# A change to a kernel

A Trainium2 kernel in raw Bass. Each change is traced through the code before it is run; then its result is given, and at the end why.

## The inputs

From the reference program:

~~~python
D_MODEL = 2048
BATCH = 1
SEQ = 256
DEPTH = 2
N_A = DEPTH // 2
N_B = DEPTH - N_A
CHUNK = 128
D_A = D_MODEL
G_A = 16
GD_A = D_A // G_A
N_HEADS = 16
HEAD_DIM = 128
D_B = N_HEADS * HEAD_DIM
BLOCK_Q = 128
D_FF = 5632
CONV_W = 3
EPS = 1e-6
kernel_name = "yoco_gmlp_stickbreaking_hybrid"
_drawn_inputs = setup_inputs
def setup_inputs(seed: int = 0) -> dict:
    key = jax.random.key(seed)
    ks = jax.random.split(key, 24)
    f32 = jnp.float32
    def nrm(k, shape, scale):
        return jax.random.normal(k, shape, f32) * scale
    def gain(k, shape):
        return 1.0 + 0.02 * jax.random.normal(k, shape, f32)
    return {
        "x": jax.random.normal(ks[0], (BATCH, SEQ, D_MODEL), f32),
        "pre_mix_g": gain(ks[1], (DEPTH, D_MODEL)),
        "post_mix_g": gain(ks[2], (DEPTH, D_MODEL)),
        "pre_ffn_g": gain(ks[3], (DEPTH, D_MODEL)),
        "post_ffn_g": gain(ks[4], (DEPTH, D_MODEL)),
        "a_w_in": nrm(ks[5], (N_A, D_MODEL, 2 * D_A), D_MODEL ** -0.5),
        "a_v_norm_g": gain(ks[6], (N_A, D_A)),
        "a_w_spatial": nrm(ks[7], (N_A, G_A, CHUNK, CHUNK), CHUNK ** -0.5),
        "a_b_spatial": gain(ks[8], (N_A, G_A, CHUNK)),
        "a_w_out": nrm(ks[9], (N_A, D_A, D_MODEL), D_A ** -0.5),
        "kv_norm_g": gain(ks[10], (D_MODEL,)),
        "w_k": nrm(ks[11], (D_MODEL, D_B), D_MODEL ** -0.5),
        "w_v": nrm(ks[12], (D_MODEL, D_B), D_MODEL ** -0.5),
        "b_w_q": nrm(ks[13], (N_B, D_MODEL, D_B), D_MODEL ** -0.5),
        "b_w_o": nrm(ks[14], (N_B, D_B, D_MODEL), D_B ** -0.5),
        "ffn_w_up": nrm(ks[15], (DEPTH, D_MODEL, 2 * D_FF), D_MODEL ** -0.5),
        "ffn_conv_w": nrm(ks[16], (DEPTH, CONV_W, 2 * D_FF), CONV_W ** -0.5),
        "ffn_conv_b": nrm(ks[17], (DEPTH, 2 * D_FF), 0.02),
        "ffn_w_down": nrm(ks[18], (DEPTH, D_FF, D_MODEL), D_FF ** -0.5),
    }
def setup_inputs(seed=0):
    import zlib
    import numpy as np
    out = dict(_drawn_inputs(seed))
    spreads = {}
    factors = {'post_ffn_g': 3.572, 'a_v_norm_g': 16.501, 'a_b_spatial': 11.111, 'kv_norm_g': 86.701}
    for name, (base, spread) in spreads.items():
        noise = np.random.default_rng([zlib.crc32(name.encode()), seed]).standard_normal(out[name].shape)
        drawn = base * np.exp(spread * noise) if base else spread * noise
        out[name] = __import__('jax').numpy.asarray(drawn.astype(out[name].dtype))
    for name, factor in factors.items():
        out[name] = (out[name] * factor).astype(out[name].dtype)
    return out
~~~

## The kernel

This version passes the check below. Parts that the changes do not touch are left out, as marked.

~~~python
from contextlib import ExitStack
import concourse.bass as bass
from concourse import mybir
ALU = mybir.AluOpType
ACT = mybir.ActivationFunctionType
AX = mybir.AxisListType
F32 = mybir.dt.float32
F32R = mybir.dt.float32r
P = 128
BLK = 512
UK = 2
RING = 4
EPS = 1e-6
HI, LO = 0, 1
# ... lines 15 to 17 left out
        self.w, self.starts, self.step, self.pairs = w, starts, step, pairs
        self.units = w.shape[0] // (UK * P)
        self.first = before.end if before else 0
        self.block0 = before.block_end if before else 0
        self.end = self.first + 2 * pairs * self.units
        self.block_end = self.block0 + 2 * pairs
# ... lines 24 to 27 left out
def build_trunk(nc, x, pre_mix_g, post_mix_g, pre_ffn_g, post_ffn_g, a_w_in, a_v_norm_g, a_w_spatial,
                a_b_spatial, a_w_out, kv_norm_g, w_k, w_v, b_w_q, b_w_o, ffn_w_up, ffn_conv_w,
                ffn_conv_b, ffn_w_down, out):
    _, T, D = x.shape
    NH = T // P
    KT = D // P
    G = a_w_spatial.shape[1]
    FF = ffn_w_down.shape[1]
    FT = FF // P
    HEADS = w_k.shape[1] // P
    NB = D // BLK
    TB = BLK // P
    FP = FF // BLK
    TAPS = ffn_conv_w.shape[1]
    PAD = TAPS - 1
    ATT = T + P
    STEPS = HEADS // 2
    LAST = NB - 1
    SCALE = float(P) ** -0.5
    assert T == 2 * P and G == KT and HEADS == KT and a_w_spatial.shape[2] == P
    gate_v = Phase(None, a_w_in[0], (D, D + BLK), 2 * BLK, NB // 2)
    gate_u = Phase(gate_v, a_w_in[0], (0, BLK), 2 * BLK, NB // 2)
    a_out = Phase(gate_u, a_w_out[0], (0, BLK), 2 * BLK, NB // 2)
    up0 = Phase(a_out, ffn_w_up[0], (0, FF), BLK, FP)
    down0 = Phase(up0, ffn_w_down[0], (0, BLK), 2 * BLK, NB // 2)
    q_in = Phase(down0, b_w_q[0], (0, BLK), 2 * BLK, NB // 2)
    k_in = Phase(q_in, w_k, (0, BLK), 2 * BLK, NB // 2)
    v_in = Phase(k_in, w_v, (0, BLK), 2 * BLK, NB // 2)
    b_out = Phase(v_in, b_w_o[0], (0, BLK), 2 * BLK, NB // 2)
# ... lines 57 to 59 left out
    UP, DOWN = (up0, up1), (down0, down1)
    NORMED = (a_out, down0, b_out, down1)
# ... lines 62 to 67 left out
    def place(name, shape, dtype, start):
        return nc.alloc_sbuf_tensor_at(name, [shape[0], *shape[1:]], dtype, offset=start)
    def sb(name, shape, dtype=F32):
# ... lines 71 to 73 left out
        return place(name, shape, dtype, region(size))
    KB = 1024
    h = sb("h", [P, NH, D])
    raw = sb("raw", [P, RING, UK, BLK])
    w_hi = sb("w_hi", [P, RING, UK, BLK], F32R)
# ... lines 79 to 85 stand in the diff
    att_exp = place("att_exp", [P, 2, ATT], F32, x_at + 27 * KB)
    arena = region(FT * 2 * T * 4)
    u_t = place("u_t", [P, KT, T], F32, arena)
    v_nat = place("v_nat", [P, NH, G, P], F32, arena + 16 * KB)
    mix_parts = place("mix_parts", [P, KT, 2, T], F32R, arena + 32 * KB)
    ws_t = place("ws_t", [P, G, P], F32, arena + 64 * KB)
# ... lines 92 to 99 left out
    g_parts = place("g_parts", [P, FT, 2, T], F32R, arena)
    val = place("val", [P, NH, D], F32, arena)
    q_t = place("q_t", [P, HEADS, T], F32, arena + 16 * KB)
    k_t = place("k_t", [P, HEADS, T], F32, arena + 32 * KB)
    kv_parts = place("kv_parts", [P, KT, 2, T], F32R, arena + 48 * KB)
    kv_raw = place("kv_raw", [P, KT, 2, T], F32, arena + 48 * KB)
    o_parts = place("o_parts", [P, KT, 2, T], F32R, arena + 16 * KB)
# ... lines 107 to 120 left out
    diag = place("diag", [P, NH, P], F32, conv_at)
    junk = place("junk", [P, NH, BLK], F32, silu_at)
    ident = sb("ident", [P, P])
    ones_r = sb("ones_r", [P, P], F32R)
    later = sb("later", [P, P], F32R)
    ones = sb("ones", [P, P])
    row_scale = sb("row_scale", [P, T])
    mask = sb("mask", [P, P])
    NGAIN = 5 * KT
    gains = sb("gains", [P, NGAIN])
# ... lines 131 to 142 left out
    PRE_GAIN = (0, 2 * KT, KT, 3 * KT)
    KV_GAIN = 4 * KT
    KV_NORM = 2
    with ExitStack() as ctx:
        ps = ctx.enter_context(nc.psum_tensor("ps", [P, 8, BLK], F32))
        def sem(name):
            return ctx.enter_context(nc.semaphore(name))
        x_loaded = [sem(f"x_loaded{c}") for c in range(NB)]
# ... lines 151 to 169 left out
        unit_hi = sem("unit_hi")
        unit_split = sem("unit_split")
        unit_used = sem("unit_used")
        evacuated = sem("evacuated")
# ... lines 174 to 180 left out
        group_ready = sem("group_ready")
# ... lines 182 to 185 left out
        h_new = [sem(f"h_new{half}") for half in range(NH)]
# ... lines 187 to 189 left out
        diag_ready = sem("diag_ready")
        row_spread = sem("row_spread")
        row_ready = sem("row_ready")
        combined = sem("combined")
        x_turned = sem("x_turned")
        x_hi_ready = sem("x_hi_ready")
        x_ready = sem("x_ready")
        kv_kept = sem("kv_kept")
# ... lines 198 to 203 left out
        g_ready = sem("g_ready")
# ... lines 205 to 210 left out
        summed = sem("summed")
        weighted = sem("weighted")
        o_hi_ready = sem("o_hi_ready")
# ... lines 214 to 227 stand in the diff
        WEIGHTED = [28, 28, 29, 29, 31, 31, 34, 34]
        OUT_SLOT = [32, 32, 33, 33, 35, 35, 38, 38]
        def weighted_bank(j):
            return 4 + j % 4
        def kv_tiles(b):
            return range(KT * (b - 1) // (NB - 1), KT * b // (NB - 1))
# ... lines 234 to 238 left out
        def _(sp):
            def load_stream(c):
                sp.dma_start(h[:, :, c * BLK:(c + 1) * BLK], x[0, :, c * BLK:(c + 1) * BLK].rearrange(
                    "(a p) d -> p a d", p=P)).then_inc(x_loaded[c], 16)
            def load_pair(ph, i, fresh=False):
                for hb in range(2):
                    for u in range(ph.units):
# ... lines 246 to 248 left out
                        if not (fresh and k < RING):
                            sp.wait_ge(unit_split, i * (2 * ph.units) + (ph.first + k - RING + 1))
# ... lines 251 to 265 left out
        def _(pool):
# ... lines 267 to 311 left out
            for s, ph in enumerate(NORMED):
                if s == 2:
                    for j in range(STEPS):
                        pool.wait_ge(weights_ready, j + 1)
                        for c in (0, T):
                            heads = att[:, 2 * j:2 * j + 2, c:c + P]
                            last = pool.affine_select(out=heads, in_=heads, compare_op=ALU.is_gt, fill=0.0, base=0,
# ... lines 319 to 330 left out
        def _(act):
            def units(base, a, b):
                for k in range(a, b):
                    slot = k % RING
                    if isinstance(base, int):
                        act.wait_ge(raw_loaded[slot], 16 * ((base + k) // RING + 1))
                    else:
                        act.wait_ge(raw_loaded[slot], base_loads[0] + 16 * (k // RING + 1))
                    if not isinstance(base, int) or base + k >= RING:
                        act.wait_ge(unit_used, base + (k - RING + 1))
                    act.copy(w_hi[:, slot, :, :], raw[:, slot, :, :]).then_inc(unit_hi, 1)
            base_loads = [None]
            def copy_low(block_no, used, bank, scale=None):
                act.wait_ge(unit_used, used)
                act.wait_ge(evacuated, block_no)
                src = ps[:, bank:bank + TB, T:2 * T]
                ins = act.copy(low[:, :, :], src) if scale is None else act.mul(low[:, :, :], src, scale)
# ... lines 348 to 354 stand in the diff
                    if half == 0:
# ... lines 356 to 362 stand in the diff
                    for half in range(NH):
                        act.wait_ge(h_new[half], NB * (t - 1) + c + 1)
                    act.wait_ge(squared, NH * NB * t)
                else:
                    act.wait_ge(x_loaded[c], 16)
                if t + c:
                    act.wait_ge(pre_squared, NB * t + c)
                for half in range(NH):
                    last = act.activation(junk[:, half, :], h[:, half, c * BLK:(c + 1) * BLK], ACT.Square,
                                          accum_out=stream_sq[:, half, c:c + 1])
                last.then_inc(pre_squared, 1)
            def x_high(t, tiles):
                for k in tiles:
                    act.wait_ge(x_turned, KT * t + k + 1)
# ... lines 377 to 389 stand in the diff
                          ).then_inc(mix_gains_loaded, 16)
            act.preload_act_table_set("gelu_apprx_tanh_and_others")
            act.dma_start(gain_rows[2 * KT:4 * KT, :], pre_ffn_g.rearrange("l (k p) -> (l k) p", p=P)
# ... lines 393 to 407 stand in the diff
            x_high(0, range(2, TB))
            units(0, 1, 2)
            square_stream(0, 0)
            x_high(0, range(TB, 2 * TB))
            units(0, 2, 3)
            square_stream(0, 1)
            x_high(0, range(2 * TB, 3 * TB))
            units(0, 3, RING + 2)
            x_high(0, range(3 * TB, KT))
            square_stream(0, 2)
            square_stream(0, 3)
            units(0, RING + 2, gate_v.units)
# ... lines 420 to 429 stand in the diff
                act.wait_ge(combined, b + 1)
                tiles = u_t[:, b * TB:(b + 1) * TB, :]
                act.activation(tiles, tiles, ACT.Gelu_apprx_tanh).then_inc(u_ready, 1)
            U = gate_v.units
# ... lines 434 to 472 left out
            for b in range(1, NB):
                units(a_out.unit(b), 0, RING)
                square(0, b - 1)
                units(a_out.unit(b), RING, U)
# ... lines 477 to 483 stand in the diff
                act.wait_ge(conv_step, 3 * ff_block + 3)
                if not isinstance(j, int) or j:
                    act.wait_ge(gated, j)
                act.activation(silu[:, :, :], conv[:, :, :], ACT.Silu).then_inc(silu_ready, 1)
            def ffn_high(layer, i):
                act.wait_ge(gated, i + layer * FP + 1)
                act.copy(g_parts[:, bass.ds(i * TB, TB), HI, :], conv[:, :, :]).then_inc(g_hi_ready, 1)
# ... lines 491 to 526 left out
            for ph in (q_in, k_in):
                for b in range(NB):
# ... lines 529 to 531 left out
                    done, bank = ph.block0 + b - 1, column_bank((b + 1) % 2)
                    scaled = (ph is q_in) or b == 0
                    copy_low(done, ph.unit(b), bank, SCALE if scaled else None)
                    units(ph.unit(b), RING, RING + 2)
                    if ph is q_in:
                        kv_high(kv_tiles(b))
# ... lines 538 to 546 stand in the diff
                act.wait_ge(scored, j + 1)
                if j:
                    act.wait_ge(att_dve, 4 * (j - 1) + 3)
                act.activation(att_log[:, :, :], ps[:, 4:6, 0:ATT], ACT.Abs).then_inc(att_act, 1)
                act.wait_ge(att_act, 4 * j + 1)
                act.activation(att_log[:, :, :], att_log[:, :, :], ACT.Exp, scale=-1.0).then_inc(att_act, 1)
                act.wait_ge(att_act, 4 * j + 2)
                act.activation(att_log[:, :, :], att_log[:, :, :], ACT.Ln, bias=1.0).then_inc(att_act, 1)
            def att_split(j):
# ... lines 556 to 558 left out
                act.copy(sp_hi[:, :, :], att_sp[:, :, :]).then_inc(att_act, 1)
# ... lines 560 to 593 left out
        def _(dve):
            def units(base, a, b):
                for k in range(a, b):
                    slot = k % RING
                    dve.wait_ge(unit_hi, base + (k + 1))
                    dve.tensor_tensor(w_lo[:, slot, :, :], raw[:, slot, :, :], w_hi[:, slot, :, :].bitcast(F32),
                                      ALU.subtract).then_inc(unit_split, 1)
# ... lines 601 to 605 left out
            def add_low(to, low_no, bank, scale=None):
                dve.wait_ge(low_copied, low_no)
                src = ps[:, bank:bank + TB, 0:T]
                if scale is None:
                    dve.tensor_tensor(to, src, low[:, :, :], ALU.add).then_inc(evacuated, 1)
                else:
                    dve.scalar_tensor_tensor(out=to, in0=src, scalar=scale, in1=low[:, :, :],
                                             op0=ALU.mult, op1=ALU.add).then_inc(evacuated, 1)
            def scale_tokens(to, block_no, low_no):
                dve.wait_ge(evacuated, block_no + 1)
                dve.tensor_tensor(to, to, row_scale[:, :].unsqueeze(1).to_broadcast([P, TB, T]), ALU.mult
# ... lines 617 to 626 stand in the diff
                return last
            def begin_post_norm(s):
                dve.wait_ge(squared, NH * (NB * s + LAST))
                link(dve.tensor_reduce(post_sum[:, :], block_sq[:, :, 0:LAST], AX.X, ALU.add))
                link(dve.tensor_scalar(post_base[:, :], post_sum[:, :], 1.0 / D, EPS, ALU.mult, ALU.add))
            def post_norm(s, half):
                dve.wait_ge(squared, NH * (NB * s + LAST) + half + 1)
                dve.tensor_scalar(post_mean[:, half:half + 1], block_sq[:, half, LAST:NB], 1.0 / D,
                                  post_base[:, half:half + 1], ALU.mult, ALU.add).then_inc(post_meaned, 1)
                last = gain_block(s, LAST, (half,))
                if half == 0:
                    link(last)
            def update_stream(s, c, half):
                dve.wait_ge(post_scaled, NH * s + half + 1)
                if half or c < LAST:
                    dve.wait_ge(evacuated, NORMED[s].block_end - 1 + c // LAST)
                hc = h[:, half, c * BLK:(c + 1) * BLK]
                dve.scalar_tensor_tensor(out=hc, in0=mixed[:, c, half, :],
                                         scalar=post_scale[:, half:half + 1], in1=hc,
                                         op0=ALU.mult, op1=ALU.add).then_inc(h_new[half], 1)
# ... lines 647 to 651 left out
            def pre_diagonals(t):
                dve.wait_ge(pre_scaled, t + 1)
                for half in range(NH):
                    last = dve.tensor_scalar(diag[:, half, :], ident[:, :], pre_scale[:, half:half + 1], None, ALU.mult)
# ... lines 656 to 678 stand in the diff
                    c = PRE_GAIN[t] + k
# ... lines 680 to 685 stand in the diff
                    dve.scalar_tensor_tensor(out=kv_parts[:, k, LO, :], in0=kv_raw[:, k, LO, :],
                                             scalar=gains[:, KV_GAIN + k:KV_GAIN + k + 1],
                                             in1=kv_parts[:, k, HI, :].bitcast(F32),
                                             op0=ALU.mult, op1=ALU.subtract).then_inc(kv_ready, 1)
            link(dve.memset(conv_in[:, :, 0:PAD], 0.0))
            dve.wait_ge(gains_turned, 1)
            dve.tensor_copy(gains[:, 0:2 * KT], ps[:, 3, 0:2 * KT]).then_inc(gains_ready, 1)
# ... lines 693 to 773 left out
            def group_low(g2):
                dve.wait_ge(group_hi, g2 + 1)
                dve.tensor_tensor(mix_parts[:, 2 * g2:2 * g2 + 2, LO, :],
                                  gate_place(g2).rearrange("p (g t) -> p g t", g=2),
                                  mix_parts[:, 2 * g2:2 * g2 + 2, HI, :].bitcast(F32), ALU.subtract
                                  ).then_inc(group_ready, 1)
# ... lines 780 to 795 left out
            for b in range(1, NB):
                units(a_out.unit(b), 0, RING)
                gain_block(0, b - 1)
                units(a_out.unit(b), RING, U)
            dve.wait_ge(taps_ready, 1)
# ... lines 801 to 809 stand in the diff
                for m in range(TB):
                    tile = i * TB + (part * FT + m)
                    w = conv_cols[:, layer, tap, bass.ds(tile, 1)]
                    src = conv_in[:, m, tap:tap + T]
# ... lines 814 to 820 left out
            def ffn_block(layer, i, part, base, a, e):
# ... lines 822 to 827 left out
                if part:
                    dve.wait_ge(silu_ready, i + (layer * FP + 1))
# ... lines 830 to 945 left out
            for c in range(NB):
                update_stream(3, c, 0)
            post_norm(3, 1)
            for c in range(NB):
                update_stream(3, c, 1)
# ... lines 951 to 958 stand in the diff
                        slot = k % RING
                        pe.wait_ge(unit_split, i * (2 * ph.units) + (ph.first + k + 1))
                        pe.wait_ge(ready, first_ready + UK * u + UK)
                        if u == 0:
                            pe.wait_ge(evacuated, i * 2 + (ph.block0 + hb - 1))
                            if t is not None and hb:
                                pe.wait_ge(row_ready, t + 1)
                        for m in range(TB):
                            for kk in range(UK):
                                kt = UK * u + kk
                                first, last = kt == 0, kt == KT - 1
                                pe.matmul(ps[:, bank + m, :], w_hi[:, slot, kk, m * P:(m + 1) * P],
                                          src[:, kt, :, :].rearrange("p a t -> p (a t)"), start=first, stop=False,
                                          skip_group_check=True)
# ... lines 973 to 1034 stand in the diff
                if u == 1:
                    turn(t, range(8, 12))
# ... lines 1037 to 1049 stand in the diff
            turn(0, range(0, 4))
            pe.wait_ge(gains_ready, 1)
            tokens_out(gate_v, 0, x_parts, x_ready, lambda u: UK * u + UK, t=0)
            pe.wait_ge(spatial_masked, 1)
            pe.wait_ge(row_ready, 1)
            for g in range(G):
                tr = pe.transpose(ps[:, 4 + g // 4, (g % 4) * P:(g % 4 + 1) * P], ws_nat[:, g, :], ident[:, :])
            tr.then_inc(spatial_turned, 1)
            for hb in range(2):
                tokens_out_block(gate_v, 1, hb, x_parts, x_ready, lambda u: UK * u + UK)
                if hb == 0:
# ... lines 1061 to 1067 left out
                    tr = pe.transpose(ps[:, 6, 0:NGAIN], gain_rows[0:NGAIN, :], ident[0:NGAIN, 0:NGAIN])
                    tr.then_inc(taps_turned, 1)
# ... lines 1070 to 1074 left out
            pe.wait_ge(evacuated, gate_u.block_end - 1)
            for g2 in range(G // 2):
                if g2 == 4:
                    pe.wait_ge(evacuated, gate_u.block_end)
                bank = mixing_bank(g2)
                bias = bias_parts[:, 2 * g2:2 * g2 + 2, :].unsqueeze(2).to_broadcast([2, 2, NH, P])
                pe.matmul(ps[:, bank, :].rearrange("p (g a t) -> p g a t", g=2, a=NH), ones_r[0:2, :], bias,
                          start=True, stop=False, skip_group_check=True)
                for j in range(4):
                    g, chunk = 2 * g2 + j // 2, j % 2
                    mm = pe.matmul(ps[:, bank, j * P:(j + 1) * P], v_nat[:, chunk, g, :], ws_t[:, g, :],
# ... lines 1086 to 1107 stand in the diff
                    pe.wait_ge(combined, NB + 2 * FP + 2 * NB)
                    if j:
                        pe.wait_ge(att_dve, 4 * (j - 1) + 3)
                    for a in range(2):
                        hd = 2 * j + a
                        pe.matmul(ps[:, 4 + a, 0:T], k_t[:, hd, 0:P], q_t[:, hd, :], start=True, stop=True)
                        mm = pe.matmul(ps[:, 4 + a, T:ATT], k_t[:, hd, P:T], q_t[:, hd, P:T], start=True, stop=True)
                    mm.then_inc(scored, 1)
                def sum_later(j):
# ... lines 1117 to 1120 left out
                    for part in (sp_hi, sp_lo):
                        pe.matmul(early, later[:, :], part[:, :, 0:T], start=(part is sp_hi), stop=False,
                                  skip_group_check=True)
                        pe.matmul(early[:, :, P:T], ones_r[:, :], part[:, :, T:ATT], start=False,
                                  stop=(part is sp_lo), skip_group_check=True)
                        mm = pe.matmul(ps[:, 7, 0:T].rearrange("p (a t) -> p a t", a=2), later[:, :],
                                       part[:, :, T:ATT], start=(part is sp_hi), stop=(part is sp_lo),
                                       skip_group_check=True)
                    mm.then_inc(summed, 1)
                def weight_values(j):
                    pe.wait_ge(evacuated, v_in.block0 + j // 2 + 1)
                    pe.wait_ge(att_ready, STEPS)
                    if j >= 4:
                        pe.wait_ge(o_ready, j - 3)
                    bank = weighted_bank(j)
                    for a in range(2):
# ... lines 1137 to 1139 left out
                        mm = pe.matmul(ps[:, bank, a * T + P:(a + 1) * T], val[:, 1, hd * P:(hd + 1) * P],
                                       att[:, hd, T:ATT], start=False, stop=True, skip_group_check=True)
                    mm.then_inc(weighted, 1)
                for n in range(V_UNITS + b_out.units - RING):
                    b, u = n // U, n % U
                    hb = b % 2
                    pe.wait_ge(unit_split, v_in.first + n + 1)
# ... lines 1147 to 1158 stand in the diff
                    j = step_at(n, SCORES)
                    if j is not None:
                        score(j)
# ... lines 1162 to 1171 stand in the diff
def kernel(**inputs):
    import numpy as np
    import concourse.bacc as bacc
# ... lines 1175 to 1185 left out
~~~

## The check

Each version is built for the chip and then run in the instruction-level simulator with its race detector on. The run must end, and the outputs must be finite and agree with the reference within bounds. A version can fail by a data race, a semaphore race, a deadlock, NaN or inf, wrong values, a read of memory that it has not written, or a refusal by the build. The simulator fills memory that was never written with NaN and refuses most reads of bytes that still belong to an earlier tile.

## Change 1, to the kernel above

~~~diff
--- before.py
+++ after.py
@@ -79,7 +79,7 @@
     w_lo = sb("w_lo", [P, RING, UK, BLK], F32R)
     x_at = region(32 * KB)
     x_parts = place("x_parts", [P, KT, 2, T], F32R, x_at)
-    post_gain = place("post_gain", [P, D], F32, x_at)
+    post_gain = place("post_gain", [P, D], F32, x_at + 8 * KB)
     mixed = place("mixed", [P, NB, NH, BLK], F32, x_at + 16 * KB)
     att = place("att", [P, HEADS, ATT], F32, x_at)
     log_beta = place("log_beta", [P, 2, ATT], F32, x_at + 24 * KB)
@@ -214,14 +214,37 @@
         o_ready = sem("o_ready")
         dve_order = sem("dve_order")
         stored = sem("stored")
-        def token_bank(ph, h_):
-            return 2 * h_ + (4 if ph is a_out else 0)
+        def token_bank(ph, h_, half):
+            if ph in NORMED and h_:
+                return (2, 7)[half]
+            return 2 * h_ + half + (4 if ph is a_out else 0)
         def mixing_bank(g2):
             return (g2 + 4) % 8
         def column_bank(h_, flip=0):
             return 4 * ((h_ + flip) % 2)
         def turned(k):
             return ps[:, 4 + k % 4, 0:T]
+        EARLY = 3
+        SPLIT_TILES = UK * EARLY
+        def slot_parts(n):
+            if n < EARLY:
+                return [(UK * n + j, 0) for j in range(UK)]
+            if n < 2 * EARLY:
+                return [(UK * (n - EARLY) + j, 1) for j in range(UK)]
+            return [(n, None)]
+        def slot_place(n, j):
+            bank = ps[:, 4 + n % 3, :]
+            return bank[:, j * P:(j + 1) * P] if n < 2 * EARLY else bank[:, 0:T]
+        def slot_tokens(half):
+            return slice(0, T) if half is None else slice(half * P, (half + 1) * P)
+        def row_bank(t):
+            return 7 if t else 4
+        def x_base(t):
+            return 0 if t == 0 else KT + (KT + SPLIT_TILES) * (t - 1)
+        def x_whole(t, k):
+            return x_base(t) + k + 1 + (SPLIT_TILES if t else 0)
+        def x_slot(t, n):
+            return x_base(t) + (UK * (n + 1) if n < 2 * EARLY else n + 1 + SPLIT_TILES)
         SCORES, SUMS, SOFTPLUS, SPLIT, WEIGHTS = 2, 5, 6, 7, 9
         STREAM_BEFORE = [0, 2, 3, 4]
         V_UNITS = NB * v_in.units
@@ -348,7 +371,6 @@
                 ins.then_inc(low_copied, 1)
             def square(s, b, halves=range(NH)):
                 ph = NORMED[s]
-                bank = token_bank(ph, b % 2)
                 for half in halves:
                     if s + b and half == 0:
                         act.wait_ge(squared, NH * (NB * s + b))
@@ -356,7 +378,7 @@
                         act.wait_ge(half_done, NB * s + b + 1)
                     else:
                         act.wait_ge(unit_used, ph.unit(b + 1))
-                    act.activation(junk[:, half, :], ps[:, bank + half, :], ACT.Square,
+                    act.activation(junk[:, half, :], ps[:, token_bank(ph, b % 2, half), :], ACT.Square,
                                    accum_out=block_sq[:, half, b:b + 1]).then_inc(squared, 1)
             def square_stream(t, c):
                 if t:
@@ -377,13 +399,22 @@
                     c = PRE_GAIN[t] + k
                     act.activation(x_parts[:, k, HI, :], turned(k), ACT.Copy, scale=gains[:, c:c + 1]
                                    ).then_inc(x_hi_ready, 1)
+            def slot_high(t, slots):
+                for n in slots:
+                    act.wait_ge(x_turned, KT * t + n + 1)
+                    for j, (k, half) in enumerate(slot_parts(n)):
+                        c = PRE_GAIN[t] + k
+                        act.activation(x_parts[:, k, HI, slot_tokens(half)], slot_place(n, j), ACT.Copy,
+                                       scale=gains[:, c:c + 1]).then_inc(x_hi_ready, 1)
+            def slot_keep(t, slots):
                 if t == KV_NORM:
-                    for k in tiles:
-                        act.wait_ge(x_ready, KT * t + k + 1)
-                        act.copy(kv_raw[:, k, LO, :], turned(k)).then_inc(kv_kept, 1)
+                    for n in slots:
+                        act.wait_ge(x_ready, x_slot(t, n))
+                        for j, (k, half) in enumerate(slot_parts(n)):
+                            act.copy(kv_raw[:, k, LO, slot_tokens(half)], slot_place(n, j)).then_inc(kv_kept, 1)
             def kv_high(tiles):
                 for k in tiles:
-                    act.wait_ge(kv_kept, k + 1)
+                    act.wait_ge(kv_kept, SPLIT_TILES + k + 1)
                     act.activation(kv_parts[:, k, HI, :], kv_raw[:, k, LO, :], ACT.Copy,
                                    scale=gains[:, KV_GAIN + k:KV_GAIN + k + 1]).then_inc(kv_hi_ready, 1)
             act.dma_start(gain_rows[0:2 * KT, :], pre_mix_g.rearrange("l (k p) -> (l k) p", p=P)
@@ -393,15 +424,38 @@
                           ).then_inc(gains_loaded, 16)
             act.dma_start(gain_rows[4 * KT:5 * KT, :], kv_norm_g.rearrange("(k p) -> k p", p=P)).then_inc(gains_loaded, 16)
             def turn_and_split(t, ph):
-                units(ph.first, RING - 1, RING)
-                for c in (0, 1, 2):
-                    x_high(t, range(c * TB, (c + 1) * TB))
-                    square_stream(t, c)
+                slot_high(t, (2,))
+                slot_keep(t, (0,))
+                units(ph.first, 2, 3)
+                slot_high(t, (3,))
+                slot_keep(t, (1,))
+                units(ph.first, 3, RING)
+                slot_high(t, (4,))
+                slot_keep(t, (2, 3))
+                slot_high(t, (5,))
                 units(ph.first, RING, RING + 1)
-                square_stream(t, NB - 1)
+                slot_keep(t, (4,))
+                slot_high(t, (6, 7))
+                slot_keep(t, (5, 6))
+                square_stream(t, 0)
                 units(ph.first, RING + 1, RING + 2)
-                x_high(t, range((NB - 1) * TB, KT))
-                units(ph.first, RING + 2, ph.units)
+                square_stream(t, 1)
+                slot_high(t, (8,))
+                slot_keep(t, (7,))
+                slot_high(t, (9,))
+                slot_keep(t, (8, 9))
+                square_stream(t, 2)
+                units(ph.first, RING + 2, RING + 3)
+                slot_high(t, (10, 11))
+                slot_keep(t, (10,))
+                square_stream(t, 3)
+                slot_high(t, (12,))
+                slot_keep(t, (11, 12))
+                slot_high(t, (13, 14))
+                slot_keep(t, (13, 14))
+                slot_high(t, (15,))
+                slot_keep(t, (15,))
+                units(ph.first, RING + 3, ph.units)
             act.wait_ge(gains_ready, 1)
             x_high(0, range(0, 2))
             units(0, 0, 1)
@@ -420,10 +474,9 @@
             def gelu_v(b):
                 act.wait_ge(unit_used, gate_v.unit(b + 1))
                 act.wait_ge(pre_scaled, 1)
-                bank = token_bank(gate_v, b % 2)
                 for half in range(NH):
                     last = act.activation(v_nat[:, half, b * TB:(b + 1) * TB, :].rearrange("p g d -> p (g d)"),
-                                          ps[:, bank + half, :], ACT.Gelu_apprx_tanh,
+                                          ps[:, token_bank(gate_v, b % 2, half), :], ACT.Gelu_apprx_tanh,
                                           scale=pre_scale[:, half:half + 1])
                 last.then_inc(evacuated, 1)
             def gelu_u(b):
@@ -477,7 +530,8 @@
             act.wait_ge(taps_ready, 1)
             def after_normed(s, nxt):
                 square(s, LAST, (0,))
-                units(nxt.first, 0, RING - 1)
+                units(nxt.first, 0, 2)
+                slot_high(s + 1, (0, 1))
                 square(s, LAST, (1,))
                 turn_and_split(s + 1, nxt)
             def ffn_gate_silu(ff_block, j):
@@ -538,9 +592,9 @@
                     units(ph.unit(b), RING + 2, U)
             def copy_value(b):
                 act.wait_ge(unit_used, v_in.unit(b + 1))
-                bank = token_bank(v_in, b % 2)
                 for half in range(NH):
-                    last = act.activation(val[:, half, b * BLK:(b + 1) * BLK], ps[:, bank + half, :], ACT.Copy,
+                    last = act.activation(val[:, half, b * BLK:(b + 1) * BLK],
+                                          ps[:, token_bank(v_in, b % 2, half), :], ACT.Copy,
                                           scale=pre_scale[:, half:half + 1])
                 last.then_inc(evacuated, 1)
             def att_softplus_log(j):
@@ -617,10 +671,9 @@
                                   ).then_inc(combined, 1)
             def gain_block(s, b, halves=range(NH)):
                 dve.wait_ge(post_gain_loaded, 16 * (s + 1))
-                bank = token_bank(NORMED[s], b % 2)
                 for half in halves:
                     dve.wait_ge(squared, NH * (NB * s + b) + half + 1)
-                    last = dve.tensor_tensor(mixed[:, b, half, :], ps[:, bank + half, :],
+                    last = dve.tensor_tensor(mixed[:, b, half, :], ps[:, token_bank(NORMED[s], b % 2, half), :],
                                              post_gain[:, b * BLK:(b + 1) * BLK], ALU.mult)
                     if half == NH - 1:
                         last.then_inc(evacuated, 1)
@@ -656,23 +709,31 @@
                 last.then_inc(diag_ready, 1)
             def turn_and_split(t, ph):
                 update_stream(t - 1, 0, 1)
+                slot_low(t, (2,))
+                update_stream(t - 1, 1, 1)
+                slot_low(t, (3,))
                 units(ph.first, 1, 2)
-                x_low(t, range(0, TB))
-                update_stream(t - 1, 1, 1)
-                units(ph.first, 2, RING - 1)
-                x_low(t, range(TB, 2 * TB))
+                slot_low(t, (4,))
+                units(ph.first, 2, 3)
+                slot_low(t, (5,))
+                slot_low(t, (6, 7))
+                units(ph.first, 3, RING)
+                update_stream(t - 1, 2, 0)
                 update_stream(t - 1, 2, 1)
-                units(ph.first, RING - 1, RING)
+                slot_low(t, (8, 9))
+                update_stream(t - 1, 3, 0)
                 update_stream(t - 1, 3, 1)
-                x_low(t, range(2 * TB, 3 * TB))
-                units(ph.first, RING, RING + 2)
+                units(ph.first, RING, RING + 1)
+                slot_low(t, (10, 11))
+                units(ph.first, RING + 1, RING + 2)
+                slot_low(t, (12, 13))
                 pre_means(t)
-                x_low(t, range(3 * TB, KT))
+                slot_low(t, (14, 15))
                 pre_diagonals(t)
                 units(ph.first, RING + 2, ph.units)
             def copy_row_scale(t):
                 dve.wait_ge(row_spread, t + 1)
-                dve.tensor_copy(row_scale[:, :], ps[:, 4, 0:T]).then_inc(row_ready, 1)
+                dve.tensor_copy(row_scale[:, :], ps[:, row_bank(t), 0:T]).then_inc(row_ready, 1)
             def x_low(t, tiles):
                 for k in tiles:
                     dve.wait_ge(x_hi_ready, KT * t + k + 1)
@@ -680,6 +741,16 @@
                     dve.scalar_tensor_tensor(out=x_parts[:, k, LO, :], in0=turned(k), scalar=gains[:, c:c + 1],
                                              in1=x_parts[:, k, HI, :].bitcast(F32),
                                              op0=ALU.mult, op1=ALU.subtract).then_inc(x_ready, 1)
+            def slot_low(t, slots):
+                for n in slots:
+                    dve.wait_ge(x_hi_ready, x_slot(t, n))
+                    for j, (k, half) in enumerate(slot_parts(n)):
+                        at_tokens = slot_tokens(half)
+                        c = PRE_GAIN[t] + k
+                        dve.scalar_tensor_tensor(out=x_parts[:, k, LO, at_tokens], in0=slot_place(n, j),
+                                                 scalar=gains[:, c:c + 1],
+                                                 in1=x_parts[:, k, HI, at_tokens].bitcast(F32),
+                                                 op0=ALU.mult, op1=ALU.subtract).then_inc(x_ready, 1)
             def kv_low(tiles):
                 for k in tiles:
                     dve.wait_ge(kv_hi_ready, k + 1)
@@ -801,9 +872,10 @@
             def after_normed(s, nxt):
                 begin_post_norm(s)
                 post_norm(s, 0)
-                for c in range(NB):
-                    update_stream(s, c, 0)
+                update_stream(s, 0, 0)
+                update_stream(s, 1, 0)
                 units(nxt.first, 0, 1)
+                slot_low(s + 1, (0, 1))
                 post_norm(s, 1)
                 turn_and_split(s + 1, nxt)
             def ffn_taps(layer, i, part, tap, ff_block):
@@ -951,8 +1023,55 @@
         @block.tensor
         def _(pe):
             U = gate_v.units
-            def columns_out(ph, i, src, ready, first_ready, flip=0, t=None):
-                for hb in range(2):
+            def early_columns(bank, u, src, half):
+                tokens = slice(half * P, (half + 1) * P)
+                for m in range(TB):
+                    to = ps[:, bank + m, :].rearrange("p (a t) -> p a t", a=2)
+                    for kk in range(UK):
+                        kt = UK * u + kk
+                        pe.matmul(to[:, :, tokens], w_hi[:, u, kk, m * P:(m + 1) * P], src[:, kt, :, tokens],
+                                  start=(kt == 0 and half == 0), stop=False, skip_group_check=True)
+                        if half == NH - 1:
+                            mm = pe.matmul(ps[:, bank + m, 0:T], w_lo[:, u, kk, m * P:(m + 1) * P],
+                                           src[:, kt, HI, :], start=False, stop=False, skip_group_check=True)
+                if half == NH - 1:
+                    mm.then_inc(unit_used, 1)
+            def first_columns(ph, t):
+                bank = column_bank(0)
+                pe.wait_ge(evacuated, ph.block0 - 1)
+                for u in range(EARLY):
+                    pe.wait_ge(unit_hi, ph.first + u + 1)
+                    pe.wait_ge(x_ready, x_slot(t, u))
+                    early_columns(bank, u, x_parts, 0)
+                    if u:
+                        turn_slots(t, (EARLY + u - 1,))
+                for u in range(EARLY):
+                    pe.wait_ge(unit_split, ph.first + u + 1)
+                    pe.wait_ge(x_ready, x_slot(t, EARLY + u))
+                    early_columns(bank, u, x_parts, 1)
+                    turn_slots(t, ((5,), (6, 7), (8,))[u])
+                for u in range(EARLY, ph.units):
+                    slot = u % RING
+                    pe.wait_ge(unit_split, ph.first + u + 1)
+                    for m in range(TB):
+                        for kk in range(UK):
+                            kt = UK * u + kk
+                            if m == 0:
+                                pe.wait_ge(x_ready, x_whole(t, kt))
+                            pe.matmul(ps[:, bank + m, :], w_hi[:, slot, kk, m * P:(m + 1) * P],
+                                      x_parts[:, kt, :, :].rearrange("p a t -> p (a t)"), start=False, stop=False,
+                                      skip_group_check=True)
+                            mm = pe.matmul(ps[:, bank + m, 0:T], w_lo[:, slot, kk, m * P:(m + 1) * P],
+                                           x_parts[:, kt, HI, :], start=False, stop=kt == KT - 1,
+                                           skip_group_check=True)
+                        if u == EARLY and m == 1:
+                            turn_slots(t, (9,))
+                    mm.then_inc(unit_used, 1)
+                    turn_slots(t, {3: (10, 11), 4: (12, 13), 5: (14, 15)}.get(u, ()))
+                    if u == 6:
+                        spread(t)
+            def columns_out(ph, i, src, ready, first_ready, flip=0, t=None, blocks=range(2)):
+                for hb in blocks:
                     bank = column_bank(hb, flip)
                     for u in range(ph.units):
                         k = hb * ph.units + u
@@ -973,62 +1092,76 @@
                                 mm = pe.matmul(ps[:, bank + m, 0:T], w_lo[:, slot, kk, m * P:(m + 1) * P],
                                                src[:, kt, HI, :], start=False, stop=last, skip_group_check=True)
                         mm.then_inc(unit_used, 1)
-                        if t is not None and hb == 0:
-                            turn_rest(t, u)
-            def tokens_out_half(ph, hb, u, half, src, bank):
+            def tokens_out_half(ph, hb, u, half, src):
                 slot = (hb * ph.units + u) % RING
                 t0 = half * P
                 for kk in range(UK):
                     kt = UK * u + kk
                     first, last = kt == 0, kt == UK * ph.units - 1
-                    to = ps[:, bank + half, :]
+                    to = ps[:, token_bank(ph, hb, half), :]
                     pe.matmul(to, src[:, kt, HI, t0:t0 + P], w_hi[:, slot, kk, :], start=first, stop=False)
                     pe.matmul(to, src[:, kt, HI, t0:t0 + P], w_lo[:, slot, kk, :], start=False, stop=False)
                     mm = pe.matmul(to, src[:, kt, LO, t0:t0 + P], w_hi[:, slot, kk, :], start=False, stop=last)
                 return mm
-            def tokens_out_unit(ph, hb, u, src, bank):
-                tokens_out_half(ph, hb, u, 0, src, bank)
-                tokens_out_half(ph, hb, u, 1, src, bank).then_inc(unit_used, 1)
-            def last_units(ph, i, hb, src, ready, count, bank):
+            def tokens_out_unit(ph, hb, u, src):
+                tokens_out_half(ph, hb, u, 0, src)
+                tokens_out_half(ph, hb, u, 1, src).then_inc(unit_used, 1)
+            def last_units(ph, i, hb, src, ready, count, t=None):
                 for u in range(ph.units - RING, ph.units):
                     pe.wait_ge(unit_split, i * (2 * ph.units) + (ph.first + hb * ph.units + u + 1))
                     pe.wait_ge(ready, count(u))
-                    mm = tokens_out_half(ph, hb, u, 0, src, bank)
+                    mm = tokens_out_half(ph, hb, u, 0, src)
                 mm.then_inc(half_done, 1)
                 for u in range(ph.units - RING, ph.units):
-                    tokens_out_half(ph, hb, u, 1, src, bank).then_inc(unit_used, 1)
-            def tokens_out(ph, i, src, ready, count, t=None):
+                    tokens_out_half(ph, hb, u, 1, src).then_inc(unit_used, 1)
+                    if t is not None and u == ph.units - 2:
+                        pe.wait_ge(evacuated, ph.block_end - 1)
+                        turn_slots(t, (0, 1))
+                if t is not None:
+                    turn_slots(t, (2,))
+            def tokens_out(ph, i, src, ready, count, t=None, turn_next=None):
                 for hb in range(2):
-                    tokens_out_block(ph, i, hb, src, ready, count, t if hb == 0 else None)
-            def tokens_out_block(ph, i, hb, src, ready, count, t=None):
-                bank = token_bank(ph, hb)
+                    tokens_out_block(ph, i, hb, src, ready, count, t if hb == 0 else None,
+                                     turn_next if hb else None)
+            def tokens_out_block(ph, i, hb, src, ready, count, t=None, turn_next=None):
                 for u in range(ph.units - RING if ph in NORMED else ph.units):
                     pe.wait_ge(unit_split, i * (2 * ph.units) + (ph.first + hb * ph.units + u + 1))
                     pe.wait_ge(ready, count(u))
                     if u == 0 and not (ph is gate_v and isinstance(i, int) and i == 0):
                         pe.wait_ge(evacuated, i * 2 + (ph.block0 + hb - 1))
-                    tokens_out_unit(ph, hb, u, src, bank)
+                    tokens_out_unit(ph, hb, u, src)
                     if t is not None:
                         turn_rest(t, u)
                 if ph in NORMED:
-                    last_units(ph, i, hb, src, ready, count, bank)
+                    last_units(ph, i, hb, src, ready, count, turn_next)
             def turn(t, tiles):
                 for k in tiles:
                     if k % TB == 0:
-                        if t:
-                            for half in range(NH):
-                                pe.wait_ge(h_new[half], NB * (t - 1) + k // TB + 1)
-                        else:
-                            pe.wait_ge(x_loaded[k // TB], 16)
+                        pe.wait_ge(x_loaded[k // TB], 16)
                     if k >= 4:
-                        if t == KV_NORM:
-                            pe.wait_ge(kv_kept, k - 4 + 1)
-                        else:
-                            pe.wait_ge(x_ready, KT * t + k - 4 + 1)
+                        pe.wait_ge(x_ready, k - 4 + 1)
                     for half in range(NH):
                         tr = pe.transpose(turned(k)[:, half * P:(half + 1) * P], h[:, half, k * P:(k + 1) * P],
                                           ident[:, :])
                     tr.then_inc(x_turned, 1)
+            def turn_slots(t, slots):
+                for n in slots:
+                    if n >= 3:
+                        pe.wait_ge(x_ready, x_slot(t, n - 3))
+                        if t == KV_NORM:
+                            pe.wait_ge(kv_kept, x_slot(t, n - 3) - x_base(t))
+                    for j, (k, half) in enumerate(slot_parts(n)):
+                        for a in ((0, 1) if half is None else (half,)):
+                            pe.wait_ge(h_new[a], NB * (t - 1) + k // TB + 1)
+                            c = a * P if half is None else j * P
+                            tr = pe.transpose(ps[:, 4 + n % 3, c:c + P], h[:, a, k * P:(k + 1) * P], ident[:, :])
+                    tr.then_inc(x_turned, 1)
+            def spread(t):
+                pe.wait_ge(diag_ready, t + 1)
+                for half in range(NH):
+                    mm = pe.matmul(ps[:, row_bank(t), half * P:(half + 1) * P], ones[:, :], diag[:, half, :],
+                                   start=True, stop=True)
+                mm.then_inc(row_spread, 1)
             def turn_rest(t, u):
                 if u == 0:
                     turn(t, range(4, 8))
@@ -1037,13 +1170,7 @@
                 if u == 3:
                     turn(t, range(12, KT))
                 if u == 6:
-                    if t == KV_NORM:
-                        pe.wait_ge(kv_kept, KT - 3)
-                    pe.wait_ge(diag_ready, t + 1)
-                    for half in range(NH):
-                        mm = pe.matmul(ps[:, 4, half * P:(half + 1) * P], ones[:, :], diag[:, half, :],
-                                       start=True, stop=True)
-                    mm.then_inc(row_spread, 1)
+                    spread(t)
             pe.wait_ge(constants, 8)
             pe.wait_ge(mix_gains_loaded, 16)
             pe.transpose(ps[:, 3, 0:2 * KT], gain_rows[0:2 * KT, :], ident[0:2 * KT, 0:2 * KT]).then_inc(gains_turned, 1)
@@ -1086,22 +1213,25 @@
                                    start=False, stop=(j == 3), skip_group_check=True)
                 mm.then_inc(group_mixed, 1)
             pe.wait_ge(group_gated, 4)
-            with pe.Fori(0, a_out.pairs) as i:
-                tokens_out(a_out, i, mix_parts, group_ready, lambda u: u + 1)
+            tokens_out(a_out, 0, mix_parts, group_ready, lambda u: u + 1)
+            tokens_out(a_out, 1, mix_parts, group_ready, lambda u: u + 1, turn_next=1)
             for layer in range(2):
                 t = 1 + 2 * layer
-                turn(t, range(0, 4))
-                columns_out(UP[layer], 0, x_parts, x_ready, KT * t, t=t)
+                def g_count(u):
+                    return layer * FP + (UK * u + 1) // TB + 1
+                first_columns(UP[layer], t)
+                columns_out(UP[layer], 0, x_parts, x_ready, x_whole(t, -1), t=t, blocks=(1,))
                 with pe.Fori(1, FP) as i:
-                    columns_out(UP[layer], i, x_parts, x_ready, KT * t)
-                with pe.Fori(0, DOWN[layer].pairs) as i:
-                    tokens_out(DOWN[layer], i, g_parts, g_ready, lambda u: layer * FP + (UK * u + 1) // TB + 1)
+                    columns_out(UP[layer], i, x_parts, x_ready, x_whole(t, -1))
+                tokens_out(DOWN[layer], 0, g_parts, g_ready, g_count)
                 if layer == 1:
+                    tokens_out(DOWN[layer], 1, g_parts, g_ready, g_count)
                     break
-                turn(2, range(0, 4))
-                columns_out(q_in, 0, x_parts, x_ready, KT * 2, t=2)
+                tokens_out(DOWN[layer], 1, g_parts, g_ready, g_count, turn_next=2)
+                first_columns(q_in, 2)
+                columns_out(q_in, 0, x_parts, x_ready, x_whole(2, -1), t=2, blocks=(1,))
                 with pe.Fori(1, q_in.pairs) as i:
-                    columns_out(q_in, i, x_parts, x_ready, KT * 2)
+                    columns_out(q_in, i, x_parts, x_ready, x_whole(2, -1))
                 with pe.Fori(0, k_in.pairs) as i:
                     columns_out(k_in, i, kv_parts, kv_ready, 0)
                 def score(j):
@@ -1147,12 +1277,12 @@
                     if b < NB:
                         if u == 0:
                             pe.wait_ge(evacuated, v_in.block0 + b - 1)
-                        tokens_out_unit(v_in, hb, u, kv_parts, token_bank(v_in, hb))
+                        tokens_out_unit(v_in, hb, u, kv_parts)
                     else:
                         pe.wait_ge(o_ready, u + 1)
                         if u == 0:
                             pe.wait_ge(evacuated, b_out.block0 - 1)
-                        tokens_out_unit(b_out, 0, u, o_parts, token_bank(b_out, 0))
+                        tokens_out_unit(b_out, 0, u, o_parts)
                     j = step_at(n, SUMS)
                     if j is not None:
                         sum_later(j)
@@ -1162,10 +1292,9 @@
                     for j in range(STEPS):
                         if n == WEIGHTED[j]:
                             weight_values(j)
-                last_units(b_out, 0, 0, o_parts, o_ready, lambda u: u + 1, token_bank(b_out, 0))
+                last_units(b_out, 0, 0, o_parts, o_ready, lambda u: u + 1)
                 tokens_out_block(b_out, 0, 1, o_parts, o_ready, lambda u: u + 1)
-                with pe.Fori(1, b_out.pairs) as i:
-                    tokens_out(b_out, i, o_parts, o_ready, lambda u: u + 1)
+                tokens_out(b_out, 1, o_parts, o_ready, lambda u: u + 1, turn_next=3)
 _INS = ['x', 'pre_mix_g', 'post_mix_g', 'pre_ffn_g', 'post_ffn_g', 'a_w_in', 'a_v_norm_g', 'a_w_spatial',
         'a_b_spatial', 'a_w_out', 'kv_norm_g', 'w_k', 'w_v', 'b_w_q', 'b_w_o', 'ffn_w_up', 'ffn_conv_w',
         'ffn_conv_b', 'ffn_w_down']
~~~

### Trace

1. Hunks in order.
- `post_gain` moves to `x_at + 8 * KB`.
- `token_bank` takes a half and gives (2, 7) for block 1 of the NORMED phases. New helpers define 16 slots in banks 4, 5, 6, `row_bank` and counts for `x_ready`/`x_hi_ready`.
- ACT: `square`, `slot_high`, `slot_keep`, a shifted `kv_kept` count, a new `turn_and_split`, `gelu_v`, `after_normed`, `copy_value`.
- DVE: `gain_block`, `turn_and_split`, `copy_row_scale`, `slot_low`, `after_normed`.
- PE: `early_columns`, `first_columns`, `columns_out(blocks)`, `last_units` with turns, `turn` for t=0 only, `turn_slots`, `spread`, and Fori loops over two pairs unrolled.

2. Counts. Slots 0..5 carry two half tiles each and slots 6..15 one whole tile, so 12+10=22 increments per t≥1. `x_base(1)`=16, `x_base(2)`=38, `x_base(3)`=60, matching KT+6=22. `x_slot(t,5)`=base+12, `x_slot(t,6)`=base+13, `x_slot(t,15)`=base+22. `x_whole(t,6)`=base+13, equal to slot 6. `columns_out` gets `x_whole(t,-1)`=base+6 and adds 2u+2, which names tile 2u+1 whole. `x_turned` rises once per slot, so `KT*t+n+1` stands. `kv_high(0)` waits for 7: slots 0..2 give 6, and tile 0 half 1 is the 7th. Counts agree.

3. SBUF aliasing. `x_parts` holds 2 KiB per tile, so `post_gain` (8 KiB) now covers tiles 4..7 and its last block covers tile 7. Does `slot_high(s+1,(0,1))`, issued before half 1 is finished, touch live data? It writes tiles 0..3, bytes 0..8 KiB, which are free. Slot 2 writes tiles 4 and 5, on the gains of blocks 0 and 1; those reads precede `wait_ge(evacuated, ph.block_end - 1)` on PE. Tile 7 is slot 7, turned only after `h_new[1]` reaches 4(t-1)+2; that update follows `gain_block(s, LAST, (1,))` on the in-order DVE. The move is what makes the early writes lawful.

4. `mixed` at 16 KiB puts block c under tiles 8+2c and 9+2c. Tile 8 waits for h_new of c=2 in both halves, after block 0 was read. Tiles 12 and 13 wait for c=3, after block 2. Tiles 14 and 15 wait for c=3 itself. All are read first.

5. The `post_gain` load: for s=2 it lands on `att`, heads 5 to 10 now instead of 0 to 5. Its waits are in left-out lines. If they follow all of `weighted` it is clean; a wait cut to the first heads would race. This stays open.

6. PSUM, bank 2. `first_columns` waits only for `evacuated` ≥ block0-1, yet bank 2 holds half 0 of the last block. Is it read before `early_columns` writes banks 0..3? PE also waits `x_ready` ≥ x_slot(t,0). DVE produces that in `slot_low(s+1,(0,1))`, after `post_norm(s,0)` read bank 2, and that read itself waited for `squared` from ACT. Half 1 sits in bank 7, outside 0..3 and outside slots 4..6. Banks 0 and 1 (and 4, 5 for a_out) are covered by block_end-1.

7. Bank 7's other users. a_out hb=1 follows hb=0, whose last unit waited `group_ready` 8, after mixing banks 2 and 7. down hb=1 waits `evacuated` ≥ block0, so all up blocks are out. b_out hb=1 follows `o_ready` 8 in `last_units`. `spread` writes bank 7 after x_ready of tiles 12 and 13, later than the half 1 gain read. Columns block 1 then waits `row_ready`.

8. Accumulation flags. `early_columns` starts only at kt=0, half 0, on columns 0..127 and 256..383. Per the Trainium skill's PSUM page, first_mm clears the bits of the whole bank, so half 1's non-start matmul at kt=0 overwrites columns 128..255 and 384..511 and later ones add. The w_lo product over 0:T comes after both halves of that tile have been written. Units 0..2 all run half 0, then half 1; no second start clears a partial sum. Both access patterns are [P,2,128], and the operands stay float32r.

9. Bank reuse between slots. Slot n writes bank 4+n%3 after x_ready of slot n-3 and, for t=2, kv_kept of it. `slot_low` waits for both high parts of its slot, `slot_keep` for both low parts, so ACT and DVE never read the same bank together there. After slot 15 (bank 4), ACT's `slot_keep(t,(15,))` precedes the copy for unit 7, and columns block 1 waits `unit_split` beyond it. Closed by ACT order.

10. Deadlock, start, t=2, the tightest. ACT `units(first,0,2)` needs unit_used base-3 and base-2, given by PE's u=18 and u=19 of 22 in the second half, before the turn at u=20. The turn needs h_new[0] of c=0, which DVE supplies after squared half 0 (from `half_done`). Slot 2 needs c=1 half 0, issued before `slot_low((0,1))`. The half 1 square needs u=21, which does not wait on slot 2.

11. Deadlock, middle. Slot 3 (after u=1) needs kv_kept 2: `slot_keep(0)` is issued before `slot_high(3)`. Slot 4 needs 4: keep 1 done. Slot 5 needs unit_split first+1 and kv_kept 6: keeps 2 and 3 precede `slot_high(5)`. ACT unit 4 needs unit_used base+1, given just before slot 5. Slots 6, 7 need kv 8, 10: keep 4 precedes. Slot 8 needs 12 (keep 5) and h_new c=2, from DVE after `units(3,RING)`, whose unit_hi exists. Slot 9 needs 13 (keep 6).

12. Deadlock, end. Slots 10, 11 need kv 14, 15: keeps 7 and 8 precede. Slots 12, 13 need 16, 17: keeps 9 and 10 precede; `slot_keep(10)` needs DVE's `slot_low((10,11))`, reached after unit 4's split. Slots 14, 15 need 18, 19: keeps 11, 12 precede `slot_high((13,14))`, and x_ready 12 is issued as soon as slot 12's high is done. PE at u=5 needs unit_split 6, issued before `slot_low((12,13))`. `pre_means` needs `square_stream(t,3)`, earlier on ACT. PE u=6 needs unit 6: ACT copied it, and DVE splits it after `pre_diagonals`; `spread` follows. No cycle appears.

13. KV bytes. `kv_raw` LO lies inside `g_parts` of down0 (88 KiB arena). The first `slot_keep` follows `square(s, LAST, (1,))`, which waited for all of `unit_used`, so PE has finished reading. Ring slots: down has 22 units, 88 in total, a multiple of 4, so `w_hi[:, u]` is the right slot.

14. Weighing. No printed fault was found. The riskiest access is the early write of banks 0..3 over bank 2, closed by `pe.wait_ge(x_ready, x_slot(t, u))`. The remaining doubt is the unseen wait of the moved `post_gain` load over `att`. The forecast is a pass.

Verdict before the run: it passes the check (chance of passing: 80 in 100).

### Result

The version passed the check. It also gave the right result on a Trainium2 chip.

## Why change 1 passed

A near version failed with a data race:

~~~text
PsumBankConflict: PSUM bank conflict (core 0): DVE READ(ps) and the earlier Activation READ(ps) both use PSUM bank 4, partitions 0-31, and nothing orders them: the earlier instruction is Activation instruction #160 and engine DVE is only synchronized with Activation instructions through #159.
Prior Instruction I-2532 : ACT Activation out=[dt.float32r@x_parts_53_set+512:[[8192, 128], [1, 128]]] in=[dt.float32@ps_set+2176:[[4096, 128], [1, 128]], 0, dt.float32@gains_97_set+33:[[80, 128], [1, 1]], 0] func=ActivationFunctionType.Copy  update:S[x_hi_ready]++1
[cut]
~~~

From that version to this one:

~~~diff
--- before.py
+++ after.py
@@ -80,5 +80,5 @@
     x_at = region(32 * KB)
     x_parts = place("x_parts", [P, KT, 2, T], F32R, x_at)
-    post_gain = place("post_gain", [P, D], F32, x_at)
+    post_gain = place("post_gain", [P, D], F32, x_at + 8 * KB)
     mixed = place("mixed", [P, NB, NH, BLK], F32, x_at + 16 * KB)
     att = place("att", [P, HEADS, ATT], F32, x_at)
@@ -744,7 +744,7 @@
             def slot_low(t, slots):
                 for n in slots:
+                    dve.wait_ge(x_hi_ready, x_slot(t, n))
                     for j, (k, half) in enumerate(slot_parts(n)):
                         at_tokens = slot_tokens(half)
-                        dve.wait_ge(x_hi_ready, x_slot(t, n) - len(slot_parts(n)) + j + 1)
                         c = PRE_GAIN[t] + k
                         dve.scalar_tensor_tensor(out=x_parts[:, k, LO, at_tokens], in0=slot_place(n, j),
~~~

The easiest place to break is the split slot. Slots 0 to 5 pack two half tiles into one bank: `bank[:, j * P:(j + 1) * P]`. ACT reads both for `HI`, then DVE reads both for `LO`. Different columns of one bank still collide. The PSUM page requires ordering by bank and quadrant, and reads against reads count. `dve.wait_ge(x_hi_ready, x_slot(t, n))` before the `j` loop holds DVE until both ACT reads are done.

The near version waited per half tile. For t=1, slot 0, its first wait was 18 - 2 + 0 + 1 = 17. That covers only ACT's first read, while the second could still be in bank 4. The message fits: ACT #160 reads `ps` at 2176, which is bank 4, column 128, and writes `x_parts` at 512, which is tile 1. DVE was synchronized only through #159. The DVE instruction is not printed; likely it is slot 0's first `scalar_tensor_tensor`. The passing wait asks for 18.

The other differing line moves `post_gain` off tiles 0 to 3, which `slot_high(s + 1, (0, 1))` now writes before the last half's gain is applied. At `x_at`, its last block would lie under tile 3. By the code that is a second overlap; the printed message does not show it, and that placement alone is not run.

The trace in hindsight. Step 9 decided it: "`slot_low` waits for both high parts of its slot", the wait the near version had weakened. Step 3 closed the other differing line, with tiles 4 and 5 under gain blocks 0 and 1 and tile 7 under block 3. Recounted: 12 + 10 = 22 increments, bases 16, 38 and 60, and `kv_kept` 7 for tile 0. Step 14 ranked the reuse of bank 2 as riskiest; it is sound, but the near version broke at the packed slots. Step 5 left open the `post_gain` load over `att`, which rests on left-out lines. The pass settles that doubt for the simulator's race check; the correct chip result is separate evidence and does not prove that ordering.

To carry over. When a change packs several pieces into one PSUM bank and two engines read them in turn, check that the second engine waits for the first engine's last read of the bank, not for its own piece.
